# A change to a kernel

A Trainium2 kernel in raw Bass. Each change is traced through the code before it is run; then its result is given, and at the end why.

## The inputs

From the reference program:

~~~python
D_MODEL = 1024
BATCH = 1
SEQ = 512
DEPTH = 2
BLOCK = 128
A_WIDTH = D_MODEL // 2
A_HEAD_DIM = 64
A_HEADS = A_WIDTH // A_HEAD_DIM
A_KV_HEADS = A_HEADS // 4
WINDOW = 128
B_WIDTH = D_MODEL - A_WIDTH
SSM_GROUP = 16
SSM_GROUPS = B_WIDTH // SSM_GROUP
SSM_STATE = 64
DT_MIN = 0.001
DT_MAX = 0.1
C_WIDTH = D_MODEL
C_HEADS = A_HEADS
C_HEAD_DIM = C_WIDTH // C_HEADS
C_KV_HEADS = C_HEADS // 4
IDX_HEADS = 8
IDX_DIM = 64
TOPK_MAX = 256
NUM_BUCKETS = 32
REL_MAX_DIST = 1024
EPS = 1e-6
NEG_INF = -1e30
EVEN_SPLITS = (A_WIDTH, A_KV_HEADS * A_HEAD_DIM, A_KV_HEADS * A_HEAD_DIM, A_WIDTH, B_WIDTH, B_WIDTH)
ODD_SPLITS = (C_WIDTH, C_KV_HEADS * C_HEAD_DIM, C_KV_HEADS * C_HEAD_DIM, C_WIDTH,
              IDX_HEADS * IDX_DIM, IDX_DIM, IDX_HEADS)
N_EVEN = (DEPTH + 1) // 2
N_ODD = DEPTH // 2
HEAD_DIM = 64
N_HEADS_TOTAL = D_MODEL // HEAD_DIM
N_MEM_HEADS = 4
N_MIX_HEADS = N_HEADS_TOTAL - N_MEM_HEADS
D_MIX = N_MIX_HEADS * HEAD_DIM
MEM_TOKENS = 256
D_FF = 2816
def setup_inputs(seed=0):
    out = dict(first_inputs(seed))
    for name, value in second_inputs(seed + 1).items():
        if name != "x":
            out[name + "_2"] = value
    return out
def setup_inputs(seed=0):
    import zlib
    import numpy as np
    out = dict(_drawn_inputs(seed))
    spreads = {}
    factors = {'norm_g': 3.103,
     'ev_q_norm_g': 8.0,
     'ev_k_norm_g': 8.0,
     'ev_sinks': 4.864,
     'ev_ssm_log_dt': 3.827,
     'ev_ssm_a_re': 200.0,
     'ev_ssm_a_im': 3.757,
     'ev_ssm_b_re': 4.757,
     'ev_ssm_b_im': 4.728,
     'ev_ssm_c_re': 4.676,
     'ev_ssm_c_im': 4.864,
     'ev_glu_b': 8.0,
     'od_q_norm_g': 8.0,
     'od_k_norm_g': 8.0,
     'norm_mem_2': 4.65,
     'conv_b_2': 18.815,
     'norm_ffn_2': 3.645,
     'b_forget_2': 54.024}
    for name, (base, spread) in spreads.items():
        noise = np.random.default_rng([zlib.crc32(name.encode()), seed]).standard_normal(out[name].shape)
        drawn = base * np.exp(spread * noise) if base else spread * noise
        out[name] = __import__('jax').numpy.asarray(drawn.astype(out[name].dtype))
    for name, factor in factors.items():
        out[name] = (out[name] * factor).astype(out[name].dtype)
    return out
~~~

## The kernel

This version passes the check below. Parts that the changes do not touch are left out, as marked.

~~~python
import math
from contextlib import ExitStack
import numpy as np
import concourse.bass as bass
from concourse import mybir
F32 = mybir.dt.float32
F32R = mybir.dt.float32r
BF16 = mybir.dt.bfloat16
I32 = mybir.dt.int32
ALU = mybir.AluOpType
ACT = mybir.ActivationFunctionType
P = 128
S = 512
T = S // P
D = 1024
KD = D // P
# ... lines 17 to 33 left out
C_NORM_G, C_MIX, C_MEM, C_FFN, C_GLU, C_SKIP, C_EQ, C_EK, C_OQ, C_OK = 0, 16, 32, 48, 64, 72, 76, 77, 78, 79
# ... lines 35 to 42 left out
    def at(self, n):
        return self.base + n
# ... lines 45 to 49 left out
    def at(self, n):
        return self.base + n
# ... lines 52 to 241 left out
            chain = self.quarter(CHAIN, k)
            dve.tensor_tensor(chain, self.quarter(self.a, k), chain, ALU.subtract).then_inc(W.summed, 1)
    def high(self, act, m):
        W, n, kk = self.W, self.slot(m), self.kk
        act.wait_ge(W.used, n - SPLIT + 1)
        if m in "12":
            act.wait_ge(*{"1": (W.loaded[self.a], self.arrived["11"]), "2": (W.loaded[CHAIN], self.arrived["21"])}[m])
        for k in range(kk):
            if m in "57":
                act.wait_ge(W.combined, self.combined + (kk if m == "7" else 0) + k + 1)
            if m in "64":
                act.wait_ge(W.summed, self.sums + (kk if m == "4" else 0) + k + 1)
            act.activation(W.parts(n)[0][:, k, :], self.source(m, k), ACT.Copy).then_inc(W.hi_by_act, 1)
    def low(self, dve, m):
        W, n = self.W, self.slot(m)
        hi, lo = W.parts(n)
        for k in range(self.kk):
            dve.wait_ge(W.hi_by_act, W.highs[n] + k + 1)
            ins = dve.tensor_tensor(lo[:, k, :], self.source(m, k), hi[:, k, :].bitcast(F32), ALU.subtract)
        ins.then_inc(W.lo_by_dve, 1)
def block_kernel(nc, t, out):
    ctx = ExitStack()
    with ctx:
        sb = lambda name, shape, dt=F32: ctx.enter_context(nc.sbuf_tensor(name, shape, dt))
        sig = lambda name: Signal(ctx, nc, name)
        W = Weights(ctx, nc)
        def tiles(w, k0, kk):
            return w[k0 * P:(k0 + kk) * P, :].rearrange("(k p) n -> p k n", p=P)
        def wide(w, c0, width, kd=KD):
            first = len(W.slots)
            for c in range(c0, c0 + width, 256):
                n = min(256, c0 + width - c)
                W.add(kd, n, [(0, tiles(w, 0, kd)[:, :, c:c + n])])
            return first
        def deep(w, k_first, k_tiles):
            first = len(W.slots)
            for half in range(2):
                for k in range(k_first, k_first + k_tiles, 4):
                    kk = min(4, k_first + k_tiles - k)
                    W.add(kk, 512, [(0, tiles(w, k, kk)[:, :, half * 512:half * 512 + 512])])
            return first
        ev, od, fox, dil = t["ev_w_in"][0], t["od_w_in"][0], t["w_in_fox_2"][0], t["w_in_dil_2"][0]
        AW, CW, FW = AH * AD, CH * CD, FH * FD
        u0 = AW + 256 + 512
        w_ev_u = [wide(ev, u0, 128), wide(ev, u0 + 128, 128), wide(ev, u0 + 256, 256)]
        w_ev_q = wide(ev, 0, AW)
        w_ev_k = len(W.slots)
        W.add(KD, 2 * AD, [(0, tiles(ev, 0, KD)[:, :, AW:AW + 2 * AD])])
        w_ev_ga = [wide(ev, AW + 256, 256), 0]
        w_ev_v = wide(ev, AW + 128, 128)
        w_ev_ga[1] = wide(ev, AW + 512, 256)
        w_ev_gb = [wide(ev, AW + 256 + 1024, 256), wide(ev, AW + 256 + 1280, 128), 0]
        w_glu = len(W.slots)
        for half in range(2):
            W.add(4, 512, [(0, tiles(t["ev_glu_w"][0], 0, 4)[:, :, half * 512:half * 512 + 512])])
        w_ev_gb[2] = wide(ev, AW + 256 + 1408, 128)
        w = deep(t["ev_w_out"][0], 0, KD)
        w_ev_out = [[w, w + 1], [w + 2, w + 3]]
        w_od_qi = [wide(od, 2 * CW + 512, 256), 0]
        w_od_ki = len(W.slots)
        ki0 = 2 * CW + 512 + IH * ID
        W.add(KD, ID + IH, [(0, tiles(od, 0, KD)[:, :, ki0:ki0 + ID + IH])])
        w_od_qi[1] = wide(od, 2 * CW + 512 + 256, 256)
        w_od_k = wide(od, CW, 256)
        w_od_q = wide(od, 0, CW)
        w_od_v = wide(od, CW + 256, 256)
        w_od_gate = wide(od, CW + 512, CW)
        def deep_half(w, half, k_first, k_tiles):
            first = len(W.slots)
            for k in range(k_first, k_first + k_tiles, 4):
                kk = min(4, k_first + k_tiles - k)
                W.add(kk, 512, [(0, tiles(w, k, kk)[:, :, half * 512:half * 512 + 512])])
# ... lines 314 to 320 stand in the diff
            w_mem_v[layer] = wide(t["w_mem_kv_2"][layer], 256, 256)
        w_od_out[1] = deep_half(t["od_w_out"][0], 1, 0, KD)
        for layer in range(2):
            w_in = (fox, dil)[layer]
            w_q[layer], w_k[layer], w_v[layer] = [0] * 3, [0] * 3, [0] * 3
            w_q[layer][0] = wide(w_in, 0, 256)
            w_k[layer][0] = wide(w_in, FW, 256)
            if layer == 0:
                w_forget = wide(w_in, 3 * FW, P)
            w_v[layer][0] = wide(w_in, 2 * FW, 256)
            w_qm[layer] = wide(w_in, 3 * FW + (FH if layer == 0 else 0), 256)
            for i in range(1, 3):
                w_q[layer][i] = wide(w_in, 256 * i, 256)
                w_k[layer][i] = wide(w_in, FW + 256 * i, 256)
                w_v[layer][i] = wide(w_in, 2 * FW + 256 * i, 256)
            w_out[layer] = deep(t["w_out_2"][layer], 0, KD)
            for part, (u0, units) in enumerate(PARTS):
                w_up[layer, part] = len(W.slots)
                down = tiles(t["w_down_2"][layer], u0, units)
                quarters = {f"{odd + 1}{half + 1}": down[:, odd::2, half * 512:half * 512 + 512] for odd in range(2) for half in range(2)}
                up = tiles(t["w_up_2"][layer], 0, KD)
                for i in range(u0, u0 + units):
                    if i == u0 + units - 2:
                        arrived_12 = W.add_first_quarter(units // 2, quarters["12"])
                    W.add(KD, 256, [(0, up[:, :, i * P:(i + 1) * P]), (P, up[:, :, DFF + i * P:DFF + (i + 1) * P])], i >= SPLIT, part > 0 and i == u0)
                w_down[layer, part] = W.add_group(units // 2, quarters, arrived_12)
        h = sb("h", [P, T, D])
        h_at = nc.sbuf_base - T * D * 4
        x_hi = sb("x_hi", [P, KD, S], F32R)
        x_lo = sb("x_lo", [P, KD, S], F32R)
        col = sb("col", [P, C_COLS])
        ident = sb("ident", [P, P])
        head_sum = sb("head_sum", [P, 2, 40])
        eps_col = sb("eps_col", [P, 1])
        pih_col = sb("pih_col", [P, 1])
        neg_sink = sb("neg_sink", [P, AH])
        glu_half = sb("glu_half", [P, 16])
        seam_stat = sb("seam_stat", [P, 3, T])
        ps = ctx.enter_context(nc.psum_tensor("ps", [P, 8, 512], F32))
        bias_rows = nc.dram_tensor("bias_rows", [2, AH, BX], F32, kind="Internal")
        dve_link, act_link = sig("dve_link"), sig("act_link")
        def linker(eng, link):
            def run(ins):
                link.passed(1)
                ins.then_inc(link.s, 1)
                eng.wait_ge(link.s, link.base)
            return run
        def stage():
            return nc.Block()
        sem = lambda name: ctx.enter_context(nc.semaphore(name))
        counts = {}
        def tally(name, total):
            s, base = counts[name] if name in counts else (sem(name), 0)
            counts[name] = (s, base + total)
            return Tally(s, base)
        out_groups = [(0, 4), (4, 4)]
        KB = 1024
        def product(pe, o, w, x, start, stop, token_major, again=False):
            for i, (a, b) in enumerate(((w[0], x[0]), (w[0], x[1]), (w[1], x[0]))):
                l, r = (b, a) if token_major else (a, b)
                mm = pe.matmul(o, l, r, start=start and i == 0, stop=stop and i == 2, skip_group_check=again)
            return mm
        class Out:
            def __init__(self, slots, groups, operand, banks, order=None):
                self.slots, self.groups, self.operand, self.banks = slots, groups, operand, banks
                natural = [k for k0, kk in groups for k in range(k0, k0 + kk)]
                self.order = (order or natural, natural)
                self.summed, self.added = tally("out_summed", 6), tally("out_added", 8)
            def part(self, pe, half, g, tile, ks=None):
                k0, kk = self.groups[g]
                hi, lo = W.parts(self.slots[half][g])
# ... lines 392 to 422 left out
        class Seam:
            def __init__(self, out_, gain, banks, normed):
                self.out, self.gain, self.banks, self.normed = out_, gain, banks, normed
# ... lines 426 to 431 left out
            def turn(self, pe, tile):
                pe.wait_ge(self.scaled.s, self.scaled.at(tile + 1))
                for k in range(KD):
                    mm = pe.transpose(self.bank(k)[:, (tile % 2) * P:(tile % 2) * P + P], self.normed[:, tile % 2, k * P:(k + 1) * P],
# ... lines 436 to 463 left out
                self.begin(pe, first + 1, banks[2:], 1, n).then_inc(W.used, 1)
            def square(self, act, link, tile):
                link(act.activation(self.normed[:, tile % 2, :], h[:, tile, :], ACT.Square, accum_out=seam_stat[:, 0, tile:tile + 1]))
            def two_tiles(self, dve, inverse):
                for tile in range(2):
                    self.out.add(dve, 1, tile)
                    inverse(tile)
            def preload(self, act):
                linker(act, act_link)(act.activation(seam_stat[:, 0, 0:1], eps_col[:, 0:1], ACT.Sqrt))
            def scalar(self, act):
                link = linker(act, act_link)
                normed = self.normed
                def scaled(tile):
                    act.wait_ge(self.out.added.s, self.out.added.at(4 + tile + 1))
                    if tile >= 2:
                        act.wait_ge(self.turned.s, self.turned.at(4 if tile == 3 else 1))
                    self.square(act, link, tile)
                    act.activation(seam_stat[:, 1, tile:tile + 1], seam_stat[:, 0, tile:tile + 1], ACT.Sqrt, scale=1.0 / D,
                                   bias=eps_col[:, 0:1]).then_inc(self.rooted.s, 1)
                    act.wait_ge(self.inverted.s, self.inverted.at(tile + 1))
                    act.activation(normed[:, tile % 2, :], h[:, tile, :], ACT.Copy,
                                   scale=seam_stat[:, 2, tile:tile + 1]).then_inc(self.scaled.s, 1)
                def hi(half):
                    for k in range(4, KD):
                        act.wait_ge(self.turned.s, self.turned.at(4 * half + k // 2 + 1))
                        act.activation(self.x(x_hi, k, half), self.bank(k), ACT.Copy,
                                       scale=col[:, self.gain + k:self.gain + k + 1]).then_inc(self.hi_ready.s, 1)
                for tile in range(3):
                    scaled(tile)
                hi(0)
                scaled(3)
                hi(1)
            def vector(self, dve):
                link = linker(dve, dve_link)
                def inverse(tile):
                    dve.wait_ge(self.rooted.s, self.rooted.at(tile + 1))
                    dve.reciprocal(seam_stat[:, 2, tile:tile + 1], seam_stat[:, 1, tile:tile + 1]).then_inc(self.inverted.s, 1)
                def low(k, half):
                    if k >= 4:
                        dve.wait_ge(self.hi_ready.s, self.hi_ready.at(4 * half + (2 if k < 6 else 4)))
                    gain = col[:, self.gain + k:self.gain + k + 1]
                    dve.scalar_tensor_tensor(self.x(x_lo, k, half), self.bank(k), gain, self.x(x_hi, k, half).bitcast(F32),
                                             ALU.mult, ALU.subtract).then_inc(self.x_ready.s, 1)
                def high_low(k, half):
                    dve.wait_ge(self.turned.s, self.turned.at(4 * half + k // 2 + 1))
                    link(dve.tensor_scalar(self.x(x_hi, k, half), self.bank(k), col[:, self.gain + k:self.gain + k + 1], None, ALU.mult))
                    low(k, half)
                def add(tile):
                    self.out.add(dve, 1, tile)
                self.two_tiles(dve, inverse)
                add(2)
                high_low(0, 0)
                high_low(1, 0)
                inverse(2)
                high_low(2, 0)
                high_low(3, 0)
                low(4, 0)
                low(5, 0)
                add(3)
                low(6, 0)
                low(7, 0)
                inverse(3)
                for k in range(4):
                    high_low(k, 1)
                for k in range(4, KD):
                    low(k, 1)
        class DownSeam(Seam):
            def __init__(self, *args):
                super().__init__(*args)
                self.second_squared = sem("seam_squared")
            def tensor(self, pe, first, banks, n=P):
                out_ = self.out
# ... lines 536 to 542 stand in the diff
                self.begin_both(pe, first, banks, n)
            def square(self, act, link, tile):
                if tile == 1:
                    act.wait_ge(self.second_squared, 1)
                else:
                    super().square(act, link, tile)
            def two_tiles(self, dve, inverse):
                out_ = self.out
                for tile in range(2):
                    out_.seven(dve, tile)
                    out_.add(dve, 1, tile)
                inverse(0)
                dve.wait_ge(out_.added.s, out_.added.at(6))
                dve.tensor_tensor_reduce(out=self.normed[:, 1, :], in0=h[:, 1, :], in1=h[:, 1, :], scale=1.0, scalar=0.0, op0=ALU.mult,
                                         op1=ALU.add, accum_out=seam_stat[:, 0, 1:2]).then_inc(self.second_squared, 1)
                inverse(1)
        class Entry(Seam):
            def __init__(self, gain, banks, normed, arrived):
                self.gain, self.banks, self.normed = gain, banks, normed
                self.rooted, self.inverted, self.scaled = tally("norm_rooted", T), tally("norm_inverted", T), tally("norm_scaled", T - 1)
                self.turned, self.hi_ready, self.x_ready = tally("norm_turned", 8), tally("norm_hi", 2 * KD), tally("norm_x", 2 * KD)
                self.arrived, self.second_squared, self.second_scaled = arrived, sem("entry_squared"), sem("entry_scaled")
            def turn_two(self, pe, first):
                pe.wait_ge(self.scaled.s, self.scaled.at(3 if first else 1))
                if first == 0:
                    pe.wait_ge(self.second_scaled, 1)
                for k in range(KD):
                    for tile in (first, first + 1):
                        mm = pe.transpose(self.bank(k)[:, (tile % 2) * P:(tile % 2) * P + P], self.normed[:, tile % 2, k * P:(k + 1) * P],
                                          ident[:, :])
                    if k % 2 == 1:
                        mm.then_inc(self.turned.s, 1)
            def tensor(self, pe, banks_free):
                self.turn_two(pe, 0)
                for i in range(2):
                    hi, lo = W.parts(w_ev_u[i])
                    for k in range(KD):
                        if k == 0:
                            pe.wait_ge(W.first_half, w_ev_u[i] + 1)
                        if k == KD // 2:
                            pe.wait_ge(W.split_done, W.nth(w_ev_u[i]))
                        pe.wait_ge(self.x_ready.s, self.x_ready.at(k + 1))
                        product(pe, ps[:, 4 + i, 0:256], [v[:, k, :] for v in (hi, lo)], [self.x(v, k, 0) for v in (x_hi, x_lo)],
                                k == 0, k == KD - 1, False)
                self.turn_two(pe, 2)
                for i in range(2):
                    self.begin(pe, w_ev_u[i], (4 + i,), 1).then_inc(W.used, 1)
                pe.wait_ge(W.first_half, w_ev_u[2] + 1)
                pe.wait_ge(banks_free, 1)
                hi, lo = W.parts(w_ev_u[2])
                for j in range(2):
                    for k in range(KD):
                        if j == 0 and k == KD // 2:
                            pe.wait_ge(W.split_done, W.nth(w_ev_u[2]))
                        mm = product(pe, ps[:, 6 + j, :], [v[:, k, j * P:(j + 1) * P] for v in (hi, lo)], [v[:, k, :] for v in xs],
                                     k == 0, k == KD - 1, False)
                mm.then_inc(W.used, 1)
            def scalar(self, act, cols_in):
                link = linker(act, act_link)
                def squared(tile):
                    act.wait_ge(self.arrived[tile], 16)
                    if tile >= 2:
                        act.wait_ge(self.turned.s, self.turned.at(4))
                    link(act.activation(self.normed[:, tile % 2, :], h[:, tile, :], ACT.Square, accum_out=seam_stat[:, 0, tile:tile + 1]))
                def rooted(tile):
                    act.activation(seam_stat[:, 1, tile:tile + 1], seam_stat[:, 0, tile:tile + 1], ACT.Sqrt, scale=1.0 / D,
                                   bias=eps_col[:, 0:1]).then_inc(self.rooted.s, 1)
                def scaled(tile):
                    act.wait_ge(self.inverted.s, self.inverted.at(tile + 1))
                    act.activation(self.normed[:, tile % 2, :], h[:, tile, :], ACT.Copy,
                                   scale=seam_stat[:, 2, tile:tile + 1]).then_inc(self.scaled.s, 1)
                def hi(half):
# ... lines 615 to 632 left out
            def vector(self, dve, cols_in, between):
# ... lines 634 to 643 left out
                second = self.normed[:, 1, :]
# ... lines 645 to 659 left out
        class EvenLayer:
# ... lines 661 to 663 left out
            def __init__(self):
                self.at = at_a
                place = at_a
                self.normed = place("a_normed", 30, [P, 2, D])
# ... lines 668 to 722 left out
                self.first = Entry(C_NORM_G, (0, 1, 2, 3), self.normed, self.x_in)
# ... lines 724 to 1478 left out
        def at(name, kb, shape, dt=F32):
            return at_a(name, 10 + kb, shape, dt)
# ... lines 1481 to 1887 left out
        odd = OddLayer(Seam(even.out, C_NORM_G + 8, (0, 1, 2, 3), even.normed), od_out)
# ... lines 1889 to 1891 left out
        normed = at("normed", 48, [P, 2, D])
        W.chain = at("w_chain", 72, [P, SLOT])
        W.third = [at("w_third0", 80, [P, 512])[:, :]] + [at_a(f"w_third{i}", 2 * i, [P, 512])[:, :] for i in (1, 2)] + [causal[:, :]]
        class Memory:
            def __init__(self, X, Y, open_):
                self.X, self.Y, self.open = X, Y, open_
                self.tiles = at("mem", 32, [P, 2, D])
# ... lines 1899 to 1911 left out
            def scalar(self, act):
                link = linker(act, act_link)
                for i in range(2):
                    act.wait_ge(self.arrived[i], 16)
                    link(act.activation(normed[:, i, :], self.tiles[:, i, :], ACT.Square, accum_out=seam_stat[:, 0, i:i + 1]))
                    act.activation(seam_stat[:, 1, i:i + 1], seam_stat[:, 0, i:i + 1], ACT.Sqrt, scale=1.0 / D,
# ... lines 1918 to 2348 left out
        class Down:
            OPERAND = {"1": 0, "2": 1, "4": 2, "5": 3, "6": 4, "7": 5, "3": 6}
            TARGET = {"X1": (0, 0), "Z": (0, 0), "Y5": (1, 1), "X6": (0, 1), "X7": (1, 0), "X7b": (1, 1), "Y3": (0, 1), "W": (1, 0)}
            READS = ("X1", "X1", "Y5", "Y5", "Z", "X6", "Z", "X6", "X7", "X7b", "Y3", "X7", "X7b", "Y3", "W", "W")
            class Added:
                LAST = (("Z", 0), ("Z", 1), ("X7b", 0), ("X7b", 1), ("Y3", 0), ("Y3", 1), ("W", 0), ("W", 1))
                def __init__(self, down):
                    self.s, self.down = down.read.s, down
                def at(self, n):
                    return self.down.taken(*self.LAST[n - 1])
            def __init__(self, group, a_hi, a_lo, pairs, n, first_ready, pair_ready, freed, u0, j0):
# ... lines 2360 to 2362 left out
                self.summed, self.read = tally("down_summed", 7), tally("down_read", 16)
                self.added = self.Added(self)
            def taken(self, what, t):
                return self.read.at([i for i, r in enumerate(self.READS) if r == what][t] + 1)
# ... lines 2367 to 2374 left out
            def last_half(self, pe):
# ... lines 2376 to 2380 left out
                for t in range(2):
                    self.sums(pe, "1", "X", t, every, True)
                pe.wait_ge(W.split_done, W.nth(g.slot("5")))
                pe.wait_ge(self.freed.s, self.freed.at(self.u0 + self.n - 2))
                pe.wait_ge(self.pair_ready.s, self.pair_ready.at(self.j0 + kk - 1))
                for t in range(2):
                    self.sums(pe, "5", "Y", t, most, True)
                pe.wait_ge(W.split_done, W.nth(g.slot("2")))
                pe.wait_ge(self.freed.s, self.freed.at(self.u0 + self.n - 1))
                for t in range(2):
                    self.sums(pe, "2", "Z", t, most, True)
                pe.wait_ge(self.pair_ready.s, self.pair_ready.at(self.j0 + kk))
                for t in range(2):
                    self.sums(pe, "5", "Y", t, last, False)
                for t in range(2):
                    self.sums(pe, "2", "Z", t, last, False)
                pe.wait_ge(W.lo_by_dve, g.lows + 1)
                for t in range(2):
                    pe.wait_ge(self.read.s, self.taken("X1", t))
                    self.sums(pe, "6", "X", t, every, False)
                pe.wait_ge(W.lo_by_dve, g.lows + 2)
                for t in range(2):
                    pe.wait_ge(self.read.s, self.taken("X6", t))
                    self.sums(pe, "7", "X", t, every, False)
            def last_tile(self, pe, tile):
                g, t = self.group, tile % 2
                if tile < 2:
                    pe.wait_ge(W.lo_by_dve, g.lows + 3)
                    pe.wait_ge(self.read.s, self.taken("Y5", t))
                    self.sums(pe, "3", "Y", t, range(g.kk), False)
                else:
                    pe.wait_ge(W.lo_by_dve, g.lows + 4)
                    if t == 0:
                        pe.wait_ge(self.freed.s, self.freed.at(self.u0 + self.n))
                    self.sums(pe, "4", "W", t, range(g.kk), True)
            def tensor(self, pe):
                self.last_half(pe)
                for tile in range(T):
                    self.last_tile(pe, tile)
            def take(self, dve, what, t, m):
                if t == 0:
                    dve.wait_ge(self.summed.s, self.summed.at(Group.ORDER.index(m) + 1))
                else:
                    dve.wait_ge(W.used, self.group.slot(m) + 1)
                r, c = self.TARGET[what]
                before = {"Z": "X1", "X7b": "Y5", "Y3": "X6", "W": "X7"}.get(what)
                if before:
                    dve.wait_ge(self.read.s, self.taken(before, t))
                hv = h[:, 2 * r + t, 512 * c:512 * c + 512]
                dve.tensor_tensor(hv, hv, ps[:, self.bank[what[0]] + t, :],
                                  ALU.subtract if what == "W" else ALU.add).then_inc(self.read.s, 1)
            def early(self, dve):
                g = self.group
                self.take(dve, "X1", 0, "1")
                self.take(dve, "X1", 1, "1")
                g.low(dve, "6")
                g.low(dve, "7")
                self.take(dve, "Y5", 0, "5")
                self.take(dve, "Y5", 1, "5")
                self.take(dve, "Z", 0, "2")
                self.take(dve, "X6", 0, "6")
                self.take(dve, "Z", 1, "2")
                self.take(dve, "X6", 1, "6")
                g.low(dve, "3")
                g.fourth_sum(dve)
                g.low(dve, "4")
            def seven(self, dve, t):
                self.take(dve, "X7", t, "7")
                self.take(dve, "X7b", t, "7")
            def add(self, dve, half, tile):
                if tile < 2:
                    self.take(dve, "Y3", tile, "3")
# ... lines 2453 to 2459 stand in the diff
                self.a = []
                for part, (_, n) in enumerate(PARTS):
                    kb = 7 * n // 2
                    self.a.append([at(f"{name}a{part}_{x}", i * kb, [P, n // 2, 7, 2 * P], F32R) for i, x in enumerate(("hi", "lo"))])
                self.cv = at(name + "cv", 56, [P, 4, 2, S])
                self.base_ready = tally("ffn_base", 2 * FC)
                self.conv_done, self.silu_done, self.freed, self.gated = (tally("ffn_" + n, FC) for n in ("conv", "silu", "freed", "gated"))
                self.made, self.high = tally("ffn_made", FC), tally("ffn_high", 2 * FC)
                self.first_ready, self.pair_ready = tally("ffn_first", FC // 2), tally("ffn_pair", FC // 2)
                self.down = [Down(w_down[layer, part], *self.a[part], self.PAIRS[part], n, self.first_ready, self.pair_ready,
                                  self.freed, u0, u0 // 2) for part, (u0, n) in enumerate(PARTS)]
                self.units = [(part, i) for part, (_, n) in enumerate(PARTS) for i in range(n)]
            def root_table(self, act):
                linker(act, act_link)(act.activation(seam_stat[:, 0, 0:1], eps_col[:, 0:1], ACT.Sqrt))
            def up_bank(self, u, half):
                part, i = self.units[u]
                return 2 * self.PAIRS[part][i % 4] + half
            def up_slot(self, u):
                part, i = self.units[u]
                return w_up[self.layer, part] + i
            def tap(self, j, half, u):
                return col[:, C_CONV + 176 * self.layer + 44 * j + FC * half + u:][:, 0:1]
            def up(self, pe, u):
                part, i = self.units[u]
                slot = self.up_slot(u)
                pe.wait_ge(W.split_done, W.nth(slot))
                hi, lo = W.parts(slot)
                if i >= 4:
                    pe.wait_ge(self.freed.s, self.freed.at(u - 3))
                elif part > 0:
                    d = self.down[part - 1]
                    last = {d.bank[what[0]]: what for what in ("X7b", "Y3", "Z", "W")}
                    pe.wait_ge(d.read.s, d.taken(last[self.up_bank(u, 0)], 1))
                for half in range(2):
                    for k in range(KD):
                        mm = product(pe, ps[:, self.up_bank(u, half), :], [w[:, k, half * P:half * P + P] for w in (hi, lo)],
                                     [x[:, k, :] for x in xs], k == 0, k == KD - 1, False)
                mm.then_inc(W.used, 1)
            def tensor(self, pe):
                for part, (u0, n) in enumerate(PARTS):
                    for u in range(max(u0, 2), u0 + n):
                        self.up(pe, u)
                    if part < len(PARTS) - 1:
                        self.down[part].tensor(pe)
            def scalar(self, act):
                cv = self.cv
                def base(u):
                    act.wait_ge(W.used, self.up_slot(u) + 1)
                    if u >= 4:
                        act.wait_ge(self.pair_ready.s, self.pair_ready.at((u - 4) // 2 + 1))
                    for half in range(2):
                        act.activation(cv[:, u % 4, half, :], ps[:, self.up_bank(u, half), :], ACT.Identity,
                                       scale=self.tap(2, half, u), bias=self.tap(3, half, u)).then_inc(self.base_ready.s, 1)
                def gate_silu(u):
                    act.wait_ge(self.conv_done.s, self.conv_done.at(u + 1))
                    act.activation(cv[:, u % 4, 1, :], cv[:, u % 4, 1, :], ACT.Silu).then_inc(self.silu_done.s, 1)
                def high_first(u):
                    part, i = self.units[u]
                    act.wait_ge(self.gated.s, self.gated.at(u + 1))
                    act.activation(self.a[part][0][:, i // 2, 0, :], cv[:, u % 4, 0, 0:2 * P], ACT.Copy).then_inc(self.high.s, 1)
                def high_pair(u):
                    part, i = self.units[u]
                    hi = self.a[part][0]
                    for c, src in ((1, cv[:, u % 4, 0, :]), (3, cv[:, (u - 1) % 4, 1, :]), (5, cv[:, u % 4, 1, :])):
                        if c == 1:
                            act.wait_ge(self.gated.s, self.gated.at(u + 1))
                        else:
                            act.wait_ge(self.made.s, self.made.at(u + (c - 3) // 2))
                        act.activation(hi[:, i // 2, c:c + 2, :].rearrange("p c n -> p (c n)"), src, ACT.Copy).then_inc(self.high.s, 1)
                def weights(part, i):
                    n = PARTS[part][1]
                    if i >= n:
                        self.down[part].group.high(act, Group.ORDER[i - n])
                    else:
                        W.high(act, w_up[self.layer, part] + i)
                for part, (u0, n) in enumerate(PARTS):
# ... lines 2536 to 2545 left out
                    for m in Group.LATE:
                        if m == "4" and part == len(PARTS) - 1:
                            self.root_table(act)
                        self.down[part].group.high(act, m)
                    if part < len(PARTS) - 1:
                        for i in range(SPLIT):
                            weights(part + 1, i)
            def vector(self, dve):
# ... lines 2554 to 2579 left out
                for part, (u0, n) in enumerate(PARTS):
                    for u in range(u0, u0 + n, 2):
# ... lines 2582 to 2585 left out
                        if u == u0 + n - 2:
                            self.down[part].group.second_sum(dve)
# ... lines 2588 to 2600 left out
                    d = self.down[part]
                    d.early(dve)
                    if part < len(PARTS) - 1:
# ... lines 2604 to 2607 left out
        class Final:
            def __init__(self, out_, gain_free):
                self.out, self.gain_free = out_, gain_free
                self.gain, self.res, self.first = at_a("final_gain", 6, [P, D]), at("res", 56, [P, T, D]), final_stat
# ... lines 2612 to 2618 left out
            def load(self, sp):
                sp.wait_ge(self.gain_free.s, self.gain_free.at(8))
                src = t["norm_final_2"].rearrange("(a d) -> a d", a=1).to_broadcast([P, D])
# ... lines 2622 to 2631 left out
                    sp.dma_start(out[0, rows, self.early(tile)], self.res[:, tile, self.early(tile)]).then_inc(self.stored, 16)
                sp.wait_ge(self.stored, 16 * 2 * T)
            def tensor(self, pe):
                self.out.last_half(pe)
                for tile in range(T):
                    self.out.last_tile(pe, tile)
            def gpsimd(self, pool):
                pool.wait_ge(self.gain_in, 16)
                for tile in range(T):
                    e = self.early(tile)
                    pool.wait_ge(self.out.added.s, self.out.added.at(tile + 1))
                    pool.tensor_tensor(self.res[:, tile, e], h[:, tile, e], self.gain[:, e], ALU.mult).then_inc(self.first_made, 1)
                    pool.wait_ge(self.first_summed, tile + 1)
                    pool.tensor_scalar(self.first[:, tile:tile + 1], seam_stat[:, 0, tile:tile + 1], 1.0 / D, EPS, ALU.mult,
                                       ALU.add).then_inc(self.first_made, 1)
                pool.wait_ge(self.first_made, 2 * T)
                for tile in range(T - 1):
                    e = self.early(tile)
                    pool.wait_ge(self.inverted.s, self.inverted.at(tile + 1))
                    pool.tensor_scalar(self.res[:, tile, e], self.res[:, tile, e], seam_stat[:, 2, tile:tile + 1], None,
                                       ALU.mult).then_inc(self.first_made, 1)
            def scalar(self, act):
                link = linker(act, act_link)
                def first(tile):
                    act.wait_ge(self.out.added.s, self.out.added.at(tile + 1))
                    act.activation(self.res[:, tile, self.late(tile)], h[:, tile, self.early(tile)], ACT.Square,
                                   accum_out=seam_stat[:, 0, tile:tile + 1]).then_inc(self.first_summed, 1)
                def root(tile):
                    act.wait_ge(self.out.added.s, self.out.added.at(4 + tile + 1))
                    act.wait_ge(self.first_made, 2 * tile + 2)
                    link(act.activation(self.res[:, tile, self.late(tile)], h[:, tile, self.late(tile)], ACT.Square,
                                        accum_out=seam_stat[:, 0, tile:tile + 1]))
                    act.activation(seam_stat[:, 1, tile:tile + 1], seam_stat[:, 0, tile:tile + 1], ACT.Sqrt, scale=1.0 / D,
                                   bias=self.first[:, tile:tile + 1]).then_inc(self.rooted.s, 1)
                for tile in range(3):
                    first(tile)
                root(0)
                first(3)
                for tile in range(1, T):
                    root(tile)
                tile = T - 1
                act.wait_ge(self.inverted.s, self.inverted.at(T))
                act.activation(self.res[:, tile, self.early(tile)], self.res[:, tile, self.early(tile)], ACT.Copy,
                               scale=seam_stat[:, 2, tile:tile + 1]).then_inc(self.first_ready.s, 1)
            def vector(self, dve):
                def inverse(tile):
                    dve.wait_ge(self.rooted.s, self.rooted.at(tile + 1))
                    dve.reciprocal(seam_stat[:, 2, tile:tile + 1], seam_stat[:, 1, tile:tile + 1]).then_inc(self.inverted.s, 1)
                def last(tile):
                    e = self.late(tile)
                    dve.wait_ge(self.inverted.s, self.inverted.at(tile + 1))
                    dve.scalar_tensor_tensor(self.res[:, tile, e], h[:, tile, e], seam_stat[:, 2, tile:tile + 1],
                                             self.gain[:, e], ALU.mult, ALU.mult).then_inc(self.last_ready, 1)
                def add(tile):
                    self.out.add(dve, 1, tile)
                dve.wait_ge(self.gain_in, 16)
                for tile in range(2):
                    self.out.seven(dve, tile)
                    add(tile)
                inverse(0)
                last(0)
                add(2)
                inverse(1)
                last(1)
                inverse(2)
                add(3)
                last(2)
                inverse(3)
                last(3)
        memory = Memory((3, 7, 0, 1), (2, 4, 5, 6), od_out)
        mixers, ffns = [], []
        for layer in range(2):
            mixers.append(Mixer(layer))
            ffns.append(ConvFFN(layer))
        seams = [(Seam(od_out, C_MIX, (0, 1, 2, 3), normed), Seam(mixers[0].out, C_FFN, (6, 7, 0, 1), normed)),
                 (DownSeam(ffns[0].down[-1], C_MIX + 8, (0, 1, 2, 3), normed), Seam(mixers[1].out, C_FFN + 8, (6, 7, 0, 1), normed))]
        final = Final(ffns[1].down[-1], mixers[1].freed)
        last = len(W.slots) - 1
        with stage() as b:
            @b.sync
            def _(sp):
                even.sync(sp)
                W.load(sp, w_od_qi[0])
                odd.sync(sp)
                sp.wait_ge(odd.made, 1)
                sp.dma_start(causal[:, :], t["c_causal"]).then_inc(causal_in, 16)
                sp.wait_ge(odd.turned, len(odd.steps))
                memory.sync(sp)
                mixers[0].sync(sp)
                W.load(sp, w_up[0, 0])
                W.load(sp, w_k[1][0] - RAW - SPLIT + 1)
                sp.wait_ge(W.lo_by_dve, w_down[0, len(PARTS) - 1].lows + 4)
                sp.dma_start(causal[:, :], t["c_causal"]).then_inc(causal_in, 16)
                mixers[1].sync(sp)
                W.load(sp, w_up[1, 0] + 4)
                final.load(sp)
                W.load(sp, last)
                final.store(sp)
            @b.gpsimd
            def _(pool):
                even.gpsimd(pool)
                W.split(pool, last + 1)
                final.gpsimd(pool)
            @b.tensor
            def _(pe):
                even.tensor(pe)
                odd.tensor(pe)
                memory.tensor(pe)
                pe.wait_ge(memory.ready.s, memory.ready.at(2 * KD))
                pe.wait_ge(memory.evacuated, 6)
                for layer in range(2):
                    seams[layer][0].tensor(pe, w_q[layer][0], (4, 5, 6, 7))
                    mixers[layer].tensor(pe)
                    seams[layer][1].tensor(pe, w_up[layer, 0], (2, 3, 4, 5))
                    ffns[layer].tensor(pe)
                final.tensor(pe)
            @b.scalar
            def _(act):
                even.scalar(act)
                odd.scalar(act)
                memory.scalar(act)
                for layer in range(2):
                    if layer == 0:
                        seams[layer][0].preload(act)
                    seams[layer][0].scalar(act)
                    mixers[layer].scalar(act)
                    seams[layer][1].preload(act)
                    seams[layer][1].scalar(act)
                    ffns[layer].scalar(act)
                final.scalar(act)
            @b.vector
            def _(dve):
                even.vector(dve)
                odd.vector(dve)
                memory.inverses(dve)
                for tile in range(T):
                    od_out.add(dve, 0, tile)
                memory.vector(dve)
                dve.wait_ge(causal_in, 16)
                for layer in range(2):
                    seams[layer][0].vector(dve)
                    mixers[layer].vector(dve)
                    seams[layer][1].vector(dve)
                    ffns[layer].vector(dve)
                final.vector(dve)
def constants():
    f = np.float32
    p, x = np.arange(P)[:, None], np.arange(S)[None, :]
    dist = p - x + 384
    causal = np.where(dist >= 0, f(0), f(NEG)).astype(f)
    n = np.maximum(np.arange(BX) - P, 0)
# ... lines 2783 to 2820 left out
def kernel(**inputs):
# ... lines 2822 to 2829 left out
    out = nc.dram_tensor("y", (1, S, D), F32, kind="ExternalOutput").ap()
# ... lines 2831 to 2833 left out
~~~

## The check

Each version is built for the chip and then run in the instruction-level simulator with its race detector on. The run must end, and the outputs must be finite and agree with the reference within bounds. A version can fail by a data race, a semaphore race, a deadlock, NaN or inf, wrong values, a read of memory that it has not written, or a refusal by the build. The simulator fills memory that was never written with NaN and refuses most reads of bytes that still belong to an earlier tile.

## Change 1, to the kernel above

~~~diff
--- before.py
+++ after.py
@@ -314,7 +314,7 @@
             return first
         w_od_out = [deep_half(t["od_w_out"][0], 0, 0, KD), 0]
         w_mem_k, w_mem_v, w_q, w_k, w_v, w_qm, w_out = ([0, 0] for _ in range(7))
-        PARTS = ((0, 8), (8, 8), (16, 6))
+        PARTS = ((0, 6), (6, 8), (14, 8))
         w_up, w_down = {}, {}
         for layer in range(2):
             w_mem_k[layer] = wide(t["w_mem_kv_2"][layer], 0, 256)
@@ -536,7 +536,7 @@
                 out_.last_half(pe)
                 for tile in range(T - 1):
                     out_.last_tile(pe, tile)
-                pe.wait_ge(out_.read.s, out_.taken("X7b", 1))
+                pe.wait_ge(out_.read.s, out_.taken("Y3", 1))
                 self.turn(pe, 0)
                 self.turn(pe, 1)
                 out_.last_tile(pe, T - 1)
@@ -2453,7 +2453,7 @@
                 else:
                     self.take(dve, "W", tile - 2, "4")
         class ConvFFN:
-            PAIRS = ((1, 2, 3, 0), (3, 1, 2, 0), (1, 3, 0, 2))
+            PAIRS = ((1, 2, 3, 0), (1, 3, 0, 2), (0, 1, 3, 2))
             def __init__(self, layer):
                 self.layer = layer
                 name = f"ffn{layer}_"
~~~

### Trace

1. The diff, in order.
- `PARTS` goes from 8, 8, 6 units to 6, 8, 8. This changes up and down weight slots, the sizes and addresses of the `a` tiles, and the semaphore targets built from `u0` and `n`.
- `DownSeam.tensor` waits on `taken("Y3", 1)` instead of `taken("X7b", 1)` before transposing into PSUM banks 0 to 3.
- `PAIRS` gets new bank pairs for parts 1 and 2.

2. Coverage. 6+8+8 = 22 units, starting at 0, 6 and 14. Every start and length is even, so `u0 // 2` gives pair bases 0, 3 and 7. The total is still 11 pairs.

3. Banks at handover. The `Down.bank` assignment is left out. The `freed` waits at counts n-2, n-1 and n tie Y, Z and W to units n-3, n-2 and n-1, which leaves X on n-4.
- Part 0 (n=6, pairs 1,2,3,0): X=3, Y=0, Z=1, W=2.
- Part 1 (pairs 1,3,0,2) asks for Z, X, Y, W. It then has X=1, Y=3, Z=0, W=2.
- Part 2 (0,1,3,2) again asks for Z, X, Y, W, and ends with X=0, Y=1, Z=3, W=2.

`up` waits on `d.taken(last[...], 1)` for its own bank, so no early overwrite appears. The preceding seam starts units 0 and 1 in banks 2,3 and 4,5, which are pairs 1 and 2.

4. Is the new seam wait right? The last part has X in banks 0,1 and Y in banks 2,3. `READS` puts `X7b` for t=1 at index 12 and `Y3` at index 13. The target becomes base+14, reached when both pairs are read. `last_tile(1)` is issued before this wait, so DVE can take Y3. There is no cycle here.

5. Could q work hit W before DVE reads it? W is now in banks 4,5, and the seam also receives `(4, 5, 6, 7)`. The first x half can become ready before `add(3)`. Bank 4 is read in `add(2)`, ahead of `high_low(0, 0)`. Whether bank 5 is touched before `low(7, 0)` depends on the left-out `begin_both`, so this stays unresolved.

6. SBUF placement. `kb = 7 * n // 2` gives 21 KiB for n=6 and 28 KiB for n=8, with hi at 0 and lo at `kb`. The old last part held hi 0..21 and lo 21..42. The new one holds hi 0..28 and lo 28..56, while `cv` starts at 56. `a` and `cv` stay disjoint.

7. Does part 1 overwrite part 0's operands too soon? Hi pair 3 of part 1 is at 21..28, over part 0's lo pair 0. `base(u)` waits for `W.used` of the new up slot. PE issues that up after `self.down[part].tensor(pe)`, and the Trainium skill's TensorE page says matmuls complete in program order. That overlap closes.

8. What else uses 42..56? `normed = at("normed", 48, [P, 2, D])` covers 2×1024×4 = 8 KiB, 48..56, through the same `at`. Each lo pair is 7×256×4 = 7 KiB. Pair 2 lies at 42..49 and pair 3 at 49..56. Thus `normed[:, 0]`, 48..52, covers operand 6 of pair 2 and operands 0 to 2 of pair 3. `normed[:, 1]` covers operands 3 to 6 of pair 3. The old lo ended at 42 and did not overlap.

9. Are these lo operands dead when layer 0's `DownSeam` writes `normed`? For tile 0, ACT waits `added.at(5)`, and `LAST[4]` is `("Y3", 0)`. It then runs Square into `normed[:, 0]`. PE has yet to be held through `last_tile(1)`, which reads operand 6 (48..49 among its bytes), and `last_tile(2)`, which reads operand 2 (pair 3 at 51..52). The body of `sums` is left out, but it belongs to an object given both `a_hi` and `a_lo`, and `product` multiplies weight-hi by x-lo. No printed wait makes ACT follow those matmuls; Y3 of tile 0 proves only the earlier product.

10. The final tile confirms the collision. PE performs `turn(0)`, which waits for `scaled`, before `last_tile(3)`. Product 4 for tile 3 therefore reads lo bytes already replaced by normalized activations. Tile 1's DVE reduction into `normed[:, 1]` waits only for `added.at(6)`, which completes product 3 but does not preserve operands for later seam use. This alone would damage h.

11. In `Final`, `res` starts at 56, so layer 1's last part avoids this overlap. Layer 0 decides the case. Unordered PE reads and the ACT write at 48..52 KiB come first; corrupted finite values would follow. The forecast is a data race.

Verdict before the run: it fails with a data race (chance of passing: 4 in 100).

### Result

The version failed with a data race.

~~~text
RaceCondition: Single-core race (core 0)
WRITE(normed_125) without proper synchronization with prior op READ(ffn0_a2_lo_158) which is PE instruction #5722, but this WRITE is only synchronized with PE instructions through #5714.
Prior Instruction I-8527 :  PE Matmult out=[dt.float32@ps_set+1536:[[4096, 128], [1, 512]]] in=[dt.float32r@w_hi_set+5120:[[6144, 128], [1, 512]], dt.float32r@ffn0_a2_lo_158_set+5248:[[7168, 128], [1, 128]]] start_tensor_calc=False stop_tensor_calc=False tile_size=(128, 128) tile_position=(0, 0) 
Current Instruction I-13470 : ACT Activation wait:S[down_read]>=43 out=[dt.float32@normed_125_set:[[2048, 128], [1, 1024]], dt.float32@seam_stat_set:[[12, 128], [1, 1]]] in=[dt.float32@h_set:[[4096, 128], [1, 1024]], 0, 1, 0] func=ActivationFunctionType.Square  update:S[act_link]++1
~~~

## Trying a fix

Steps 8 to 10 found this fault. ACT's Square into `normed_125` waits for `down_read` 43, which is base 32 plus the 11 of `taken("Y3", 0)`. That orders it behind PE through #5714 only, while PE #5722 reads `ffn0_a2_lo_158`.

~~~diff
--- before.py
+++ after.py
@@ -535,10 +535,10 @@
                 out_ = self.out
                 out_.last_half(pe)
-                for tile in range(T - 1):
+                for tile in range(T):
                     out_.last_tile(pe, tile)
                 pe.wait_ge(out_.read.s, out_.taken("Y3", 1))
                 self.turn(pe, 0)
                 self.turn(pe, 1)
-                out_.last_tile(pe, T - 1)
+                pe.wait_ge(out_.read.s, out_.taken("W", 1))
                 self.begin_both(pe, first, banks, n)
             def square(self, act, link, tile):
@@ -546,4 +546,6 @@
                     act.wait_ge(self.second_squared, 1)
                 else:
+                    if tile == 0:
+                        act.wait_ge(W.used, self.out.group.slot("4") + 1)
                     super().square(act, link, tile)
             def two_tiles(self, dve, inverse):
~~~

All four last tiles now precede the transposes, and ACT's first write to `normed` waits for the final product's `W.used`. DVE's reduction follows through `rooted` and `inverse(0)`. The wait for `taken("W", 1)` also protects bank 5, left open in step 5; `add(3)` needs only tiles already turned or scaled, so no cycle appears. The remaining risk is a left-out user of 42..56 KiB or an unexpected wait in `begin_both`; success is more likely than not. Chance of passing: 77 in 100.

The patched version passed the check.

The run confirms that the reported race is gone, with parts of 6, 8 and 8 kept; the patched version was not run on a chip. The patch cures the fault but gives up overlap: squares and transposes no longer run beside the last products. No run tested the `taken("W", 1)` wait alone; its need rests on the left-out `begin_both`. A `normed` outside the `a` tiles would be another mend for the reported race, but not for the doubt about bank 5.

## Why change 1 failed

The deciding rule, from the code, is that a buffer may be rewritten only after its last reader is ordered before the write. Before the change the last part had `n` = 6 and its lo ended at 42, so the address alone kept `normed` apart and no wait was needed.

On a chip the failing version would be harmed too. `last_tile(3)` follows `turn(0)` and still reads operand 2 of pair 3 at 51..52, which the normalized data has already replaced.

The trace in hindsight. The forecast was right. Steps 8 and 9 decided it. Step 10 is false where it says of the reduction that it "does not preserve operands for later seam use. This alone would damage h": `normed[:, 1]` is 52..56, operands 3 to 6 of pair 3, all consumed by `added.at(6)`. Product 4 reads operand 2 at 51..52, under `normed[:, 0]`, so that overwrite does the damage. The patched version keeps the shared bytes and orders the writes after product 4. Step 3 inferred the left-out `bank` assignment; the message's output offset 1536 is bank 3, which agrees with its Y. Step 5 is false where it says that the first x half can become ready before `add(3)`: `low(6, 0)` and `low(7, 0)` come after it in `vector`, so only k = 0 to 5 can be ready by then. Its doubt about bank 5 stays open for the failing version; the patched version waits for that bank's read before `begin_both`.

To carry over. When a change to part sizes enlarges the last part's operand tiles, recompute their end address against scratch placed by hand at a fixed offset. Then check that each write there is ordered, directly or through other waits, after the last matmul that reads the same bytes.
